# A change to a kernel

A Trainium2 kernel in raw Bass. Each change is traced through the code before it is run; then its result is given, and at the end why.

## The inputs

From the reference program:

~~~python
D_MODEL = 1024
BATCH = 1
SEQ = 512
DEPTH = 1
HEAD_DIM = 64
N_BRANCHES = 4
BRANCH_WIDTH = D_MODEL // 4
A_HEADS = BRANCH_WIDTH // HEAD_DIM
A_PATTERNS = ((128, 1), (512, 4), (2048, 16))
A_BLOCK = 128
B_HEADS = BRANCH_WIDTH // HEAD_DIM
B_LATENT = D_MODEL // 16
IDX_HEADS = 8
IDX_DIM = 32
TOPK_MAX = 256
TOPK_DIV = 4
Q_BLOCK = 128
C_HEADS = 4
C_KEY_DIM = 32
C_VAL_DIM = BRANCH_WIDTH // C_HEADS
C_GATE_RANK = 16
C_GATE_TAU = 16.0
C_CHUNK = 64
D_HEADS = 4
D_HEAD_SIZE = BRANCH_WIDTH // D_HEADS
D_DECAY_RANK = 16
D_ICLR_RANK = 16
D_GATE_RANK = 32
D_GN_EPS = 64e-5
D_IN_WIDTH = 3 * BRANCH_WIDTH + D_DECAY_RANK + D_ICLR_RANK + D_GATE_RANK
RPB_BUCKETS = 32
RPB_MAX_DIST = 2048
RPB_HEADS = A_HEADS + B_HEADS
MOE_GROUPS = 4
MOE_PER_GROUP = 8
MOE_EXPERTS = MOE_GROUPS * MOE_PER_GROUP
MOE_TOPK = 2
MOE_HIDDEN = 256
DN_ALPHA = (2 * DEPTH) ** 0.25
DN_BETA = (8 * DEPTH) ** -0.25
LN_EPS = 1e-5
IN_WIDTH = sum(w for _, w in IN_SPLITS)
DEPTH_2 = 2
GRID_W = 64
def setup_inputs(seed=0):
    out = dict(first_inputs(seed))
    for name, value in second_inputs(seed + 1).items():
        if name != "x":
            out[name + "_2"] = value
    return out
def setup_inputs(seed=0):
    import zlib
    import numpy as np
    out = dict(_drawn_inputs(seed))
    spreads = {}
    factors = {'b_kv_gain': 3.473,
     'c_norm_gain': 3.212,
     'd_w2': 3.517,
     'd_a0': 3.596,
     'd_k_k': 8.0,
     'd_k_a': 3.297,
     'd_gn_w': 4.162,
     'd_gn_b': 8.0,
     'router_g_bias': 6.278,
     'router_e_bias': 6.493,
     'norm_mem_g_2': 8.0,
     'ret_norm_g_2': 6.73,
     'pool_scale_2': 4.256,
     'na_q_norm_g_2': 8.0,
     'na_k_norm_g_2': 8.0,
     'na_rpb_2': 56.615,
     'mem_q_norm_g_2': 8.0,
     'mem_k_norm_g_2': 8.0,
     'norm_ffn_g_2': 2.965}
    for name, (base, spread) in spreads.items():
        noise = np.random.default_rng([zlib.crc32(name.encode()), seed]).standard_normal(out[name].shape)
        drawn = base * np.exp(spread * noise) if base else spread * noise
        out[name] = __import__('jax').numpy.asarray(drawn.astype(out[name].dtype))
    for name, factor in factors.items():
        out[name] = (out[name] * factor).astype(out[name].dtype)
    return out
~~~

## The kernel

This version passes the check below. Parts that the changes do not touch are left out, as marked.

~~~python
import math
from contextlib import ExitStack, contextmanager
import numpy as np
import concourse.bass as bass
from concourse import mybir
F32 = mybir.dt.float32
F32R = mybir.dt.float32r
ALU = mybir.AluOpType
ACT = mybir.ActivationFunctionType
AX = mybir.AxisListType
SEQ, D, FF, LAYERS, EXPERTS = 512, 1024, 2816, 2, 32
KT = D // 128
# ... lines 13 to 22 left out
MOE_CHUNKS = 3
# ... lines 24 to 26 left out
OVERFLOW = 2 * (-(-(2 * SEQ // (ROWS + 1)) // 2))
BASE_PASSES, OVER_PASSES = EXPERTS // 2, OVERFLOW // 2
PASSES = BASE_PASSES + OVER_PASSES
PASS_KINDS = ["base", "base"] + (OVER_PASSES - 1) * ["base", "over", "base"] + ["over"]
PASS_ORDER = [(kind, PASS_KINDS[:n].count(kind)) for n, kind in enumerate(PASS_KINDS)]
PASS_CHUNKS = 6
# ... lines 33 to 59 left out
class Order:
    def __init__(self, engine, sem):
        self.engine, self.sem, self.n = engine, sem, 0
    def __call__(self, instruction):
        instruction.then_inc(self.sem, 1)
        self.n += 1
        self.engine.wait_ge(self.sem, self.n)
class Stream:
    def __init__(self, nc, ctx, dram):
        self.dram = dram
        self.raw = ctx.enter_context(nc.sbuf_tensor("w_raw", [128, SLOTS, CHUNK], F32))
        self.hi = self.lo = None
        self.zero = ctx.enter_context(nc.sbuf_tensor("w_zero", [128, 1], F32))
        self.loaded = [ctx.enter_context(nc.semaphore(f"w_loaded{s}")) for s in range(SLOTS)]
        self.rounded = ctx.enter_context(nc.semaphore("w_rounded"))
        self.split = ctx.enter_context(nc.semaphore("w_split"))
        self.used = ctx.enter_context(nc.semaphore("w_used"))
# ... lines 77 to 116 left out
    def subtract(self, engine, upto=None):
        upto = self.to_split if upto is None else upto
        for c in range(self.n_split, upto):
            s = c % SLOTS
            engine.wait_ge(self.rounded, self.turn + (c + 1))
            engine.tensor_tensor(self.lo[:, s, :], self.raw[:, s, :], self.hi[:, s, :].bitcast(F32),
                                 ALU.subtract).then_inc(self.split, 1)
        self.n_split = upto
    def take(self, pe, n=1):
        c, b = divmod(self.blocks, 16)
        assert b + n <= 16
# ... lines 128 to 157 left out
class EarlyGates:
    def __init__(self, k, nc, ctx, first_chunk, tiles, banks, out):
        self.k, self.first, self.tiles, self.banks, self.out = k, first_chunk, tiles, banks, out
        self.loaded = [ctx.enter_context(nc.semaphore(f"gate_w_loaded{s}")) for s in range(2)]
        self.x_in = ctx.enter_context(nc.semaphore("gate_x_in"))
        self.made = ctx.enter_context(nc.semaphore("gate_made"))
        self.copied = ctx.enter_context(nc.semaphore("gate_copied"))
        self.stored = [ctx.enter_context(nc.semaphore(f"gate_stored{s}")) for s in range(2)]
# ... lines 166 to 203 left out
    def end(self, sp):
        assert self.n_stored == self.tiles
        for s in self.stored:
            sp.wait_ge(s, 8 * self.tiles)
    def check(self):
        assert self.n_copied == self.tiles and self.blocks == KT * self.tiles
@contextmanager
def stage(k, *names, drained=False):
    nc = k.nc
    with ExitStack() as ctx:
        sems = [ctx.enter_context(nc.semaphore(n)) for n in names]
# ... lines 215 to 221 left out
def memory(k, **shapes):
    with ExitStack() as ctx:
        out = []
        for name, shape in shapes.items():
# ... lines 226 to 229 left out
            out.append(ctx.enter_context(k.nc.sbuf_tensor(f"{name}_{k.tensors}", [128, *shape], dt)))
# ... lines 231 to 435 left out
def merge(k, scale_residual, x_dram, early, early_dram, tail):
    ws = k.ws
    late = [u for u in range(4 * KT) if u not in early]
    with memory(k, yh=("r", KT, SEQ), yl=("r", KT, SEQ), mh=("r", KT, SEQ), ml=("r", KT, SEQ), sig=(2, SEQ),
# ... lines 440 to 443 left out
        assert ws.blocks % 16 == 0 and (KT * len(late) + 8 * KT) % 16 == 0
# ... lines 445 to 636 left out
def attention(k, units, outs, probt, strip_loads=(), gates=None, kept=None):
    steps = len(units) // 2
    assert all(a["rows"] == slice(0, 64) and b["rows"] == slice(64, 128) and a["cols"] == b["cols"] and a["n"] == b["n"]
# ... lines 640 to 642 left out
    assert all(u["bias"] is not None or u["scale"] == 1.0 for u in units)
# ... lines 644 to 1273 left out
    before = lambda c, n: SETS * (c // 2) + n
# ... lines 1275 to 1463 left out
                            step(last)
                elif n == 7:
                    last = dve.tensor_copy(ln["s2"][:, :, :], four(bank[2][:, :]))
                elif n <= 11:
                    last = dve.tensor_tensor(ln["x"], ln["x"], four(bank[0][:, :]), ALU.add)
                elif n == 12:
                    last = dve.tensor_copy(ln["rr"].rearrange("p (h v) -> p h v", h=4)[:, 0:4:2, :],
                                           bank[1][:, 0:128].rearrange("p (h v) -> p h v", h=2))
                elif n == 13:
                    last = dve.tensor_copy(ln["uu"], bank[3][:, 0:256])
                else:
                    b = bank[2][:, 0:128].rearrange("p (a t) -> p a t", a=2)
                    if c:
                        step(dve.tensor_tensor(z[:, :, :], z[:, :, :], b, ALU.add))
                    else:
                        step(dve.tensor_copy(z[:, :, :], b))
                    step(dve.tensor_scalar(z[:, 0, :], z[:, 0, :], zs[:, 0, c:c + 1], None, ALU.mult))
                    last = dve.tensor_scalar(z[:, 1, :], z[:, 1, :], zs[:, 1, c:c + 1], None, ALU.mult)
                last.then_inc(taken[c % 2], 1)
def moe(k, gain1, bias1, gain2, bias2):
    ws = k.ws
    c0 = FIRST_CHUNKS - EARLY_CHUNKS
    expert0 = FIRST_CHUNKS
    assert ws.n_loaded == c0 and ws.n_split == c0 and ws.blocks == 16 * c0
    ws.skipped, ws.limit = EARLY_CHUNKS + EXPERTS * MOE_CHUNKS, None
    ws.plan(0)
    ws.to_load = c0 + SLOTS
    ident, ones, up, numbers = const(k, "ident"), const(k, "ones"), const(k, "up"), const(k, "count")
    route_bias = k.mats1[:, 512:548]
    four = lambda name: const(k, name).rearrange("p (q e) -> p q e", q=4)
    norm_names = norm_programs(k, k.res, gain1, bias1, k.eps[:, 0:1], True, (None,) * 5, out=k.res)[0]
    with memory(k, ring=(RING - RELOADED - 4, CHUNK), work=(13 * SEQ,), xt=(3, KT * 128), xtm=(4, D),
                router=(KT, 36), lg=(4, 36), pick=(4, 4), m=(4, 8), le=(4, 32), wide=(4, 32), hot=(2, 4, 32),
                gates=(2, 4), mask=(4, 32), rank=(4, 32), per=(4, 32), cmp=(OVERFLOW, 32), at=(8, 8),
                slot=(2, PASSES), weight_row=(MOE_CHUNKS, OVERFLOW), stats=(4, 12), moments=(4, 4), ids=("i", 2, PASSES),
                weight_ids=("i", MOE_CHUNKS, OVERFLOW)) as (
            ring, work, xt, xtm, router, lg, pick, m, le, wide, hot, gates, mask, rank, per, cmp, at, slot,
            weight_row, stats, moments, ids, weight_ids), \
            stage(k, "router_in", "logits_ready", "exp_ready", "best_ready", "rows_turned", "rows_out", "rows_stored",
                  "mask_ready", "ranks_ready", "places_ready", "slots_ready", "weights_placed", "ids_ready", "vector_order",
                  *(f"chunk_in{n}" for n in range(RING)), "g_used", "x_cleared",
                  "x_turned", "x_low", "x_high", "silu_ready", "mixed", "turned",
                  "turned_copied", "y_ready", "y_low", "y_high", "picked_in0", "picked_in1", "picked_in2", "picked_in3", "summed_y",
                  "rstd_done", "normed", "back_turned", "res_ready", "res_ready2", "tail_square_used", "tail_log_ready", "squared_rows", "params_in", *norm_names, drained=True) as (
                block, router_in, logits_ready, exp_ready, best_ready, rows_turned, rows_out, rows_stored,
                mask_ready, ranks_ready, places_ready, slots_ready, weights_placed, ids_ready, order,
                chunk_in0, chunk_in1, chunk_in2, chunk_in3, chunk_in4, chunk_in5, chunk_in6, chunk_in7, chunk_in8,
                chunk_in9, chunk_in10, chunk_in11, chunk_in12, chunk_in13, chunk_in14, chunk_in15, chunk_in16, g_used, x_cleared,
                x_turned, x_low, x_high, silu_ready, mixed, turned,
                turned_copied, y_ready, y_low, y_high, picked_in0, picked_in1, picked_in2, picked_in3, summed_y,
                rstd_done, normed, back_turned, res_ready, res_ready2, square_used, log_ready, squared_rows, params_in, *norm_sems):
        nrm = work[:, :].rearrange("p (a n) -> p a n", n=SEQ)
        norm = norm_programs(k, k.res, gain1, bias1, k.eps[:, 0:1], True,
                             (nrm[:, 0:2, :], nrm[:, 0:3, :], nrm[:, 3, :], nrm[:, 4, :], nrm[:, 5:13, :]),
                             out=k.res)[1]
        half_of_res = lambda a: k.res[:, 4 * a:4 * a + 4, :].rearrange("p a n -> p (a n)")
        slots = [ws.raw[:, 0, :], ws.raw[:, 1, :], *(k.before_halves[:, n, :] for n in range(RELOADED)),
                 *(ring[:, n, :] for n in range(RING - RELOADED - 4)), half_of_res(0), half_of_res(1)]
        assert len(slots) == RING
        chunk_in = [chunk_in0, chunk_in1, chunk_in2, chunk_in3, chunk_in4, chunk_in5, chunk_in6, chunk_in7, chunk_in8,
                    chunk_in9, chunk_in10, chunk_in11, chunk_in12, chunk_in13, chunk_in14, chunk_in15, chunk_in16]
        over_in = k.over_in
        number = lambda b, part, side: PASS_CHUNKS * b + 2 * part + side
        buffer_of = lambda b, part, side: number(b, part, side) % RING
        gathered, scattered = k.gathered, k.scattered
        picked_in = [picked_in0, picked_in1, picked_in2, picked_in3]
        x_rows = [work[:, D * s:D * s + D] for s in range(3)]
        y_rows = [work[:, D * s:D * s + D] for s in (3, 4)]
        small = [work[:, 5 * D + 256 * s:5 * D + 256 * s + 256] for s in range(6)]
        silu, mid, hid = small[0:2], small[2:4], small[4:6]
        first_y = [ring[:, 2, 0:D], ring[:, 2, D:2 * D], x_rows[0], x_rows[1]]
        second_y = [ring[:, 0, 0:D], ring[:, 0, D:2 * D], ring[:, 1, 0:D], ring[:, 1, D:2 * D]]
        row_hot = [work[:, 3 * D + 128 * n:3 * D + 128 * n + 128] for n in range(8)]
        block_hot = [work[:, 4 * D + PASSES * n:4 * D + PASSES * n + PASSES] for n in range(8)]
        squares = [work[:, D * n:D * n + D].rearrange("p (t n) -> p t n", n=128) for n in (2, 3)]
        halves = [slice(0, SEQ), slice(SEQ, 2 * SEQ)]
        tile = lambda t: slice(128 * t, 128 * t + 128)
        side_rows = [slice(ROWS * s, ROWS * s + ROWS) for s in range(2)]
        columns_of = lambda t, side: slice(128 * t + ROWS * side, 128 * t + ROWS * side + ROWS)
        column = [n if kind == "base" else BASE_PASSES + n for kind, n in PASS_ORDER]
        def wait_chunk(engine, b, part, side):
            kind, n = PASS_ORDER[b]
            if kind == "over":
                engine.wait_ge(over_in[2 * part + side], 16 * (n + 1))
            else:
                own = number(b, part, side)
                loads = sum(PASS_ORDER[c // PASS_CHUNKS][0] == "base" for c in range(own % RING, own + 1, RING))
                engine.wait_ge(chunk_in[own % RING], 16 * loads)
        def wait_used(engine, c):
            b, part = c // PASS_CHUNKS, c % PASS_CHUNKS // 2
            if part < 2:
                engine.wait_ge(g_used, 2 * b + part + 1)
            else:
                engine.wait_ge(y_ready, 2 * b + 2)
        def wait_released(engine, b, part, side):
            if number(b, part, side) >= RING:
                wait_used(engine, number(b, part, side) - RING)
        @block.sync
        def _(sp):
            def load(b, part):
                for side in range(2):
                    wait_released(sp, b, part, side)
                    e = PASS_ORDER[b][1] + BASE_PASSES * side
                    n = buffer_of(b, part, side)
                    sp.dma_start(slots[n], ws.dram[expert0 + MOE_CHUNKS * e + part, :, :]).then_inc(chunk_in[n], 16)
            sp.dma_start(router[:, :, :], k.dram["router"]).then_inc(router_in, 16)
            base = [(b, part) for b in range(PASSES) if PASS_ORDER[b][0] == "base" for part in range(MOE_CHUNKS)]
            early = [p for p in base if number(*p, 1) < RING - 2]
            assert base[:len(early)] == early
            for b, part in early:
                load(b, part)
            for q in range(4):
                sp.wait_ge(rows_out, 2 * q + 2)
                sp.dma_start(k.rows_dram[128 * q:128 * q + 128, :], xtm[:, q, :]).then_inc(rows_stored, 16)
            sp.wait_ge(rows_turned, 8)
            for b, part in base[len(early):]:
                load(b, part)
            for slot_of_raw in range(SLOTS):
                wait_used(sp, max(range(slot_of_raw, PASSES * PASS_CHUNKS, RING)))
            ws.load(sp)
            for s in range(2):
                sp.wait_ge(scattered[s], 16 * ((PASSES + 1 - s) // 2))
            for q in range(4):
                for p, y in ((0, first_y), (1, second_y)):
                    r = SEQ * p + 128 * q
                    sp.dma_start(y[q], k.picked_dram[r:r + 128, :]).then_inc(picked_in[q], 16)
            ws.to_load = c0 + SLOTS + 1
            ws.load(sp)
            sp.dma_start(k.par2[:, :], k.dram["params2"][0, :, :]).then_inc(params_in, 16)
            sp.wait_ge(params_in, 16)
        @block.gpsimd
        def _(pool):
            weight_rows = ws.dram.rearrange("c p n -> (c p) n")
            def gather(b):
                if b < 3:
                    if b == 0:
                        pool.wait_ge(x_cleared, 1)
                        pool.wait_ge(ids_ready, 1)
                        pool.wait_ge(rows_stored, 64)
                else:
                    pool.wait_ge(x_turned, 2 * b - 4)
                pool.indirect_dma_start(x_rows[b % 3], None, k.rows_dram,
                                        bass.IndirectOffsetOnAxis(ids[:, 0, column[b]:column[b] + 1], 0),
                                        bounds_check=SEQ - 1, oob_is_err=False).then_inc(gathered[b % 3], 16)
            def load_over(b):
                for part in range(MOE_CHUNKS):
                    for side in range(2):
                        wait_released(pool, b, part, side)
                        o = PASS_ORDER[b][1] + OVER_PASSES * side
                        pool.indirect_dma_start(slots[buffer_of(b, part, side)], None, weight_rows,
                                                bass.IndirectOffsetOnAxis(weight_ids[:, part, o:o + 1], 0),
                                                bounds_check=128 * (expert0 + MOE_CHUNKS * EXPERTS) - 1,
                                                oob_is_err=False).then_inc(over_in[2 * part + side], 16)
            def scatter(b):
                pool.wait_ge(y_low, b + 1)
                pool.wait_ge(y_high, b + 1)
# ... lines 1620 to 1633 stand in the diff
        @block.tensor
        def _(pe):
            norm["tensor_start"](pe, *norm_sems)
            pe.wait_ge(router_in, 16)
            for t in range(KT):
                norm["tensor"](pe, t, *norm_sems)
                for q in range(4):
                    last = pe.matmul(k.bank[4 + q][:, 0:36], k.res[:, t, tile(q)], router[:, t, :], start=t == 0,
                                     stop=t == KT - 1)
            last.then_inc(logits_ready, 1)
            for n in range(8):
                if n >= 2:
                    pe.wait_ge(rows_out, n - 1)
                for t in range(4):
                    last = pe.transpose(k.bank[2 + n % 2][:, tile(t)], k.res[:, 4 * (n % 2) + t, tile(n // 2)], ident)
                last.then_inc(rows_turned, 1)
            pe.wait_ge(mask_ready, 1)
            for q in range(4):
                for r in range(q):
                    pe.matmul(k.bank[0][:, 32 * q:32 * q + 32], ones, mask[:, r, :], start=r == 0, stop=False)
                pe.matmul(k.bank[0][:, 32 * q:32 * q + 32], up, mask[:, q, :], start=q == 0, stop=True)
            for q in range(4):
                last = pe.matmul(k.bank[1][:, 0:32], ones, mask[:, q, :], start=q == 0, stop=q == 3)
            last.then_inc(ranks_ready, 1)
            pe.wait_ge(places_ready, 2)
            for n in range(8):
                last = pe.matmul(k.bank[4][:, 0:PASSES], row_hot[n], block_hot[n], start=n == 0, stop=n == 7)
            last.then_inc(slots_ready, 1)
            def gate_up(b):
                out = k.bank[b % 2]
                for part in range(2):
                    for side in range(2):
                        wait_chunk(pe, b, part, side)
                    pe.wait_ge((x_low, x_high)[part], b + 1)
                    for t in range(4 * part, 4 * part + 4):
                        for side in range(2):
                            g = slots[buffer_of(b, part, side)]
                            last = pe.matmul(out[side_rows[side], :], xt[:, b % 3, columns_of(t, side)],
                                             g[:, SEQ * (t % 4):SEQ * (t % 4) + SEQ], start=t == 0, stop=t == KT - 1)
                    last.then_inc(g_used, 1)
            def turn_rows(b):
                pe.wait_ge(gathered[b % 3], 16 * (b // 3 + 1))
                if b:
                    pe.wait_ge(x_low, b)
                    pe.wait_ge(x_high, b)
                for half in range(2):
                    for t in range(4):
                        last = pe.transpose(k.bank[2 + half][:, tile(t)], x_rows[b % 3][:, tile(4 * half + t)], ident)
                    last.then_inc(x_turned, 1)
            def down(b):
                pe.wait_ge(turned_copied, b + 1)
                for side in range(2):
                    wait_chunk(pe, b, 2, side)
                if b:
                    pe.wait_ge(y_low, b)
                    pe.wait_ge(y_high, b)
                for half in range(2):
                    for u in range(2):
                        for side in range(2):
                            d = slots[buffer_of(b, 2, side)]
                            last = pe.matmul(k.bank[4 + half][side_rows[side], :], hid[b % 2][:, columns_of(u, side)],
                                             d[:, D * u + SEQ * half:D * u + SEQ * half + SEQ], start=u == 0,
                                             stop=u == 1)
                    last.then_inc(y_ready, 1)
            def turn_hidden(b):
                pe.wait_ge(mixed, b + 1)
                for u in range(2):
                    last = pe.transpose(k.bank[6][:, tile(u)], mid[b % 2][:, tile(u)], ident)
                last.then_inc(turned, 1)
            turn_rows(0)
            turn_rows(1)
            for b in range(PASSES):
                gate_up(b)
                if b:
                    down(b - 1)
                if b + 2 < PASSES:
                    turn_rows(b + 2)
                turn_hidden(b)
            down(PASSES - 1)
            def sum_squares(q):
# ... lines 1714 to 1719 left out
            for q in range(4):
                pe.wait_ge(normed, q + 1)
                if q == 0:
                    pe.wait_ge(y_low, PASSES)
                    pe.wait_ge(y_high, PASSES)
# ... lines 1725 to 1732 left out
        def _(act):
# ... lines 1734 to 1757 left out
            for b in range(PASSES):
# ... lines 1759 to 1762 left out
                if b + 2 < PASSES:
                    rows_low(b + 2)
            y_out_low(PASSES - 1)
# ... lines 1766 to 1797 left out
        def _(dve):
# ... lines 1799 to 1838 left out
            count, over, upto, base = (per[:, j, :] for j in range(4))
            rk, ob, ex, turn, row, blk, side, spans = (at[:, j, :] for j in range(8))
# ... lines 1841 to 1849 left out
            step(dve.tensor_reduce(over, held_by, AX.X, ALU.add))
            step(dve.tensor_tensor_scan(upto, ones[:, 0:32], over, 0.0, ALU.mult, ALU.add))
            step(dve.scalar_tensor_tensor(base, upto, EXPERTS - 1.0, over, ALU.add, ALU.subtract))
# ... lines 1853 to 1859 left out
            for of, out in ((base, ob), (numbers[:, 0:32], ex)):
# ... lines 1861 to 1873 left out
            step(dve.tensor_scalar(side, blk, float(BASE_PASSES), None, ALU.is_ge))
            step(dve.tensor_scalar(spans, blk, float(EXPERTS), None, ALU.is_ge))
            step(dve.tensor_tensor(row, row, spans, ALU.subtract))
            step(dve.tensor_scalar(spans, blk, float(EXPERTS + OVER_PASSES), None, ALU.is_ge))
            step(dve.tensor_tensor(row, row, side, ALU.add))
            step(dve.scalar_tensor_tensor(blk, side, -float(BASE_PASSES), blk, ALU.mult, ALU.add))
            step(dve.tensor_tensor(row, row, spans, ALU.add))
            step(dve.scalar_tensor_tensor(blk, spans, -float(OVER_PASSES), blk, ALU.mult, ALU.add))
# ... lines 1882 to 1886 left out
            held = work[:, 4 * D:4 * D + 8 * PASSES].rearrange("p (b e) -> p b e", e=PASSES)
            step(dve.tensor_tensor(held, first(PASSES), spread8(blk, PASSES), ALU.is_equal))
            dve.tensor_tensor(held, held, spread8(const(k, "ids"), PASSES), ALU.mult).then_inc(places_ready, 1)
            dve.wait_ge(slots_ready, 1)
            step(dve.tensor_scalar(slot[:, 0, :], k.bank[4][:, 0:PASSES], float(NOWHERE), None, ALU.add))
# ... lines 1892 to 1917 left out
            for b in range(PASSES):
# ... lines 1919 to 1922 left out
                if b + 2 < PASSES:
# ... lines 1924 to 1926 left out
            y_out_high(PASSES - 1)
# ... lines 1928 to 1944 left out
def prepare(k, i, par, eps, pj, rv, nv, mk, mv, work, lgam, bias_dram):
# ... lines 1946 to 1948 left out
    assert ws.blocks == 16 * chunk0 and ws.to_split == chunk0 + 12
# ... lines 1950 to 1963 left out
    with memory(k, made=(2, 512), tab=(60,), rcol=(4,), region=(4 * n_pad,), memh=("r", KT, 256),
# ... lines 1965 to 1968 left out
        half_names, halves = halve_programs(k, lambda t: par("mix", t), lambda engine, t: None)
        with stage(k, "mats_in", "mem_in", "tables_in", "strips_in", "share_in", "tab_in", "sel_in0", "sel_in1",
# ... lines 1971 to 1984 left out
            def select_rows(engine, c):
                engine.dma_start(made[64:96, c % 2, :], k.dram["na_rows"][:, 512 * c:512 * c + 512]).then_inc(
# ... lines 1987 to 2360 left out
def merge_and_feed_forward(k, gain, next_gain, eps, next_params, out):
# ... lines 2362 to 2365 left out
    with memory(k, ha=("r", nf, SEQ), hb=("r", nf, SEQ)) as (fh, fl):
        yh, yl, mh, ml = fh[:, 0:KT, :], fh[:, KT:2 * KT, :], fl[:, 0:KT, :], fl[:, KT:2 * KT, :]
        sig, part, silu = k.yb[:, 0:3, :], k.yb[:, 3:5, :], k.yb[:, 5:7, :]
# ... lines 2369 to 2380 left out
        assert ws.blocks % 16 == 0 and 10 * units % 16 == 0
# ... lines 2382 to 2387 left out
        with stage(k, "gate_ready", "gate_scaled", "sigmoid_ready", "branch_ready", "banks_free", "branch_rounded",
# ... lines 2389 to 2399 left out
            halves = halve_programs(k, gain, lambda engine, t: engine.wait_ge(out_added, t + 1))[1]
            next_halves = halve_programs(k, next_gain, lambda engine, t: engine.wait_ge(down_added, t + 1))[1]
# ... lines 2402 to 2480 left out
                act.wait_ge(tile_done, KT)
                act.dma_start(k.par2[:, :], next_params).then_inc(params_in, 16)
                for j in range(nf):
                    round_until(at_rows + 16 * j + KT)
                    act.wait_ge(act_scaled, j + 1)
                    act.activation(silu[:, j % 2, :], silu[:, j % 2, :], ACT.Silu).then_inc(silu_ready, 1)
                    act.wait_ge(lin_read, j + 1)
                    act.activation(fh[:, j, :], mid, ACT.Copy).then_inc(row_rounded, 1)
                if out is None:
                    act.preload_act_table_set("natural_log_exp_and_others")
                    act.wait_ge(params_in, 16)
                for t in range(KT):
                    round_until(at_down + nf * (t + 1))
                    if out is None:
                        next_halves["scalar"](act, t, *next_sems)
                        end_root["scalar"](act, t, *end_sems)
                if out is None:
                    end_root["scalar_end"](act, *end_sems)
            @block.vector
            def _(dve):
                step = Order(dve, order)
                def scale_gate(u):
                    dve.wait_ge(gate_ready, u + 1)
                    dve.tensor_tensor(sig[:, u % 3, :], k.bank[u % 4][:, :], k.rstd, ALU.mult).then_inc(gate_scaled, 1)
                for t in range(KT):
                    dve.wait_ge(branch_rounded, t + 1)
                    dve.tensor_tensor(yl[:, t, :], k.yb[:, t, :], yh[:, t, :].bitcast(F32), ALU.subtract).then_inc(
                        branch_split, 1)
                dve.wait_ge(branch_split, KT)
                scale_gate(0)
                scale_gate(1)
                for dt in range(KT):
                    for n in range(4):
                        u = 4 * dt + n
                        if u + 2 < units:
                            scale_gate(u + 2)
                        dve.wait_ge(sigmoid_ready, u + 1)
                        dve.wait_ge(branch_ready, u + 1)
                        dve.tensor_tensor(part[:, 0 if n == 0 else 1, :], sig[:, u % 3, :], k.bank[4 + u % 4][:, :],
                                          ALU.mult).then_inc(banks_free, 1)
                        dve.wait_ge(banks_free, u + 1)
                        if n == 3:
                            step(dve.tensor_tensor(mh[:, dt, :], part[:, 0, :], part[:, 1, :], ALU.add))
                        if n:
                            step(dve.tensor_tensor(part[:, 0, :], part[:, 0, :], part[:, 1, :], ALU.add))
                    dve.tensor_tensor(ml[:, dt, :], part[:, 0, :], mh[:, dt, :].bitcast(F32), ALU.subtract).then_inc(
                        merged, 1)
                    dve.wait_ge(merged, dt + 1)
                for dt in range(KT):
                    w_out["vector"](dve, dt, *out_sems)
                    root["vector"](dve, dt, *root_sems)
                    halves["vector"](dve, dt, *tile_sems)
                dve.wait_ge(rstd_ready, 1)
                for j in range(nf):
                    dve.wait_ge(act_ready, j + 1)
                    dve.tensor_tensor(silu[:, j % 2, :], ffn_bank(j, 0)[:, :], k.rstd, ALU.mult).then_inc(act_scaled, 1)
                    dve.wait_ge(lin_ready, j + 1)
                    dve.wait_ge(silu_ready, j + 1)
                    dve.tensor_tensor(mid, silu[:, j % 2, :], ffn_bank(j, 1)[:, :], ALU.mult).then_inc(lin_read, 1)
                    dve.wait_ge(row_rounded, j + 1)
                    dve.tensor_tensor(fl[:, j, :], mid, fh[:, j, :].bitcast(F32), ALU.subtract).then_inc(halved, 1)
                    dve.wait_ge(halved, j + 1)
                if out is None:
                    dve.wait_ge(params_in, 16)
                for dt in range(KT):
                    down["vector"](dve, dt, *down_sems)
                    if out is None:
                        end_root["vector"](dve, dt, *end_sems)
                        next_halves["vector"](dve, dt, *next_sems)
def drain_weights(k, c0):
    ws = k.ws
    end = c0 + LAYERS * LAYER_CHUNKS
    with stage(k) as (block,):
        @block.sync
        def _(sp):
            for c in (end + 1, end + 2):
                sp.wait_ge(ws.loaded[c % SLOTS], 16 * (c // SLOTS + 1))
def build(nc, dram):
    with ExitStack() as ctx:
        k = Kernel(nc, dram)
        k.bank = [ctx.enter_context(nc.psum_tensor(f"bank{b}", [128, 512], F32)) for b in range(8)]
        k.ws = Stream(nc, ctx, dram["weights"])
        k.gathered = [ctx.enter_context(nc.semaphore(f"gathered{n}")) for n in range(3)]
        k.over_in = [ctx.enter_context(nc.semaphore(f"over_in{n}")) for n in range(PASS_CHUNKS)]
        k.scattered = [ctx.enter_context(nc.semaphore(f"scattered{n}")) for n in range(2)]
        k.res, k.consts, k.par1, k.par2, k.mats1, k.mats2, k.eps = ctx.enter_context(memory(
            k, res=(KT, SEQ), consts=(KEPT,), par1=(P1_COLS,), par2=(P2_COLS,), mats1=(548,), mats2=(256,), eps=(6,)))
        k.bias_once = nc.dram_tensor("distance_bias_once", (8, 1024), F32, kind="Internal").ap()
        bias_dram = nc.dram_tensor("distance_bias", (8, 128, 1024), F32, kind="Internal").ap()
        k.rows_dram = nc.dram_tensor("token_rows", (SEQ, D), F32, kind="Internal").ap()
        k.picked_dram = nc.dram_tensor("picked_rows", (2 * SEQ, D), F32, kind="Internal").ap()
        grid_dram = nc.dram_tensor("grid_bias", (60, 4096), F32, kind="Internal").ap()
        gate_dram = nc.dram_tensor("early_gates", (len(EARLY), 128, SEQ), F32, kind="Internal").ap()
        k.gates = EarlyGates(k, nc, ctx, PROJECT_CHUNKS, len(EARLY),
                             [7 if 7 <= j < 10 else 6 + j % 2 for j in range(len(EARLY))], gate_dram)
        k.ws.limit = PROJECT_CHUNKS
        k.rstd = k.mats1[:, 0:SEQ]
        with halves_of_activations(k), memory(k, yb=(KT, SEQ), first_consts=(CONSTS - KEPT,)) as (k.yb, k.first_consts):
            with memory(k, pj=(T1_TILES, SEQ), av=(4, 256), cv=(4, 256)) as (pj, av, cv):
                with halves_of_weights(k), memory(k, rows=(1024,), tab=(8,), bias_rows=(1024,)) as (
                        rows, tab, bias_rows):
                    project(k, T1_TILES, pj, [(av, 256), (cv, 256)], first=split_start(k),
                            aside=distance_bias(k, bias_dram, rows, tab, bias_rows))
                k.ws.blocks, k.ws.skipped = 16 * PROJECT_CHUNKS, EARLY_CHUNKS
                k.ws.limit = FIRST_CHUNKS - EARLY_CHUNKS
                with memory(k, whole_x=(KT, SEQ), gate_rows=(2, SEQ)) as (k.gates.x, k.gates.rows):
                    mixers_ab(k, pj, av, bias_dram)
                    mixer_c(k, pj, cv)
                    tail = mixer_d(k, pj, av, cv)
                    k.gates.check()
            with halves_of_weights(k):
                merge(k, ALPHA, k.dram["xT"], EARLY, gate_dram, tail)
        with memory(k, before_halves=(RELOADED, CHUNK)) as k.before_halves:
            pass
        ctx.enter_context(halves_of_weights(k))
        par = lambda n, j: k.par1[:, P1[n] + j:P1[n] + j + 1]
        moe(k, lambda t: par("ln_g", t), lambda t: par("ln_b", t), lambda t: par("ln_g", 8 + t),
            lambda t: par("ln_b", 8 + t))
        ctx.enter_context(halves_of_activations(k))
        c0 = k.ws.blocks // 16
        for i in range(LAYERS):
            layer(k, i, grid_dram, k.dram["outT"] if i == LAYERS - 1 else None)
            assert k.ws.blocks == 16 * (c0 + (i + 1) * LAYER_CHUNKS)
        drain_weights(k, c0)
def fm_blocks(w):
    k, f = w.shape
    return w.reshape(k // 128, 128, f // 128, 128).transpose(2, 0, 1, 3).reshape(-1, 128, 128)
def tm_blocks(w):
    k, f = w.shape
    return w.reshape(k // 128, 128, f // 128, 128).transpose(0, 2, 1, 3).reshape(-1, 128, 128)
def first_gates(gate, branch):
    g, b = gate_and_branch(gate, branch)
    return g[EARLY].reshape(-1, 128, 128), merge_blocks(gate, branch, EARLY)
def gate_and_branch(gate, branch):
    g = gate.reshape(8, 128, 4, 8, 128).transpose(3, 2, 0, 1, 4).reshape(32, 8, 128, 128)
    b = branch.reshape(4, 2, 128, 8, 128).transpose(3, 0, 1, 2, 4).reshape(32, 2, 128, 128)
    return g, b
def merge_blocks(gate, branch, early=()):
    g, b = gate_and_branch(gate, branch)
    return np.concatenate([(g if what == "gate" else b)[u] for what, u in merge_order(early)])
def pair_blocks(a, b):
    x = fm_blocks(a).reshape(-1, 8, 128, 128)
    y = fm_blocks(b).reshape(-1, 8, 128, 128)
    return np.stack([x, y], axis=1).reshape(-1, 128, 128)
def weight_stream(v):
    w = v["w_in"][0]
    off = dict(aq=0, ak=256, av=512, bq=768, ckv=1024, iq=1088, ik=1344, iw=1376, cq=1384, ck=1512, cv=1640,
               ca=1896, cg=1912, dr=2168, dk=2424, dv=2680, dw=2936, da=2952, dg=2968, gate=3000)
    def cols(name, n):
        return w[:, off[name]:off[name] + n]
    low = np.zeros((D, 128), np.float32)
    low[:, 0:16] = cols("dw", 16)
    low[:, 32:48] = cols("da", 16)
    low[:, 64:96] = cols("dg", 32)
    low[:, 96:112] = cols("ca", 16)
    low[:, 112:120] = cols("iw", 8)
    fm = np.concatenate([cols("aq", 256), cols("ak", 256), cols("bq", 256), cols("iq", 256), cols("ckv", 64),
                         cols("ckv", 64)] + [cols("ik", 32)] * 4 + [low, cols("cq", 128), cols("ck", 128),
                         cols("cg", 256), cols("dr", 256), cols("dk", 256), cols("dv", 256)], axis=1)
    early, rest = first_gates(cols("gate", 4 * D), v["w_branch"][0])
    parts = [fm_blocks(fm), tm_blocks(cols("av", 256)), tm_blocks(cols("cv", 256)), np.zeros((8, 128, 128), np.float32),
             early, rest, fm_blocks(v["w_out"][0])]
    for e in range(EXPERTS):
        parts.append(tm_blocks(np.concatenate([v["moe_w_gate"][0, e], v["moe_w_up"][0, e]], axis=1)))
        parts.append(tm_blocks(v["moe_w_down"][0, e]))
    for l in range(LAYERS):
        w2 = v["w_in_2"][l]
# ... lines 2648 to 2656 left out
    assert s.shape[0] == 16 * (CHUNKS + SPARE)
# ... lines 2658 to 2783 left out
def kernel(**inputs):
# ... lines 2785 to 2788 left out
    dram = {k: nc.dram_tensor(k, x.shape, F32, kind="ExternalInput").ap() for k, x in arrays.items()}
    dram["outT"] = nc.dram_tensor("outT", (128, 8, SEQ), F32, kind="ExternalOutput").ap()
# ... lines 2791 to 2794 left out
~~~

## The check

Each version is built for the chip and then run in the instruction-level simulator with its race detector on. The run must end, and the outputs must be finite and agree with the reference within bounds. A version can fail by a data race, a semaphore race, a deadlock, NaN or inf, wrong values, a read of memory that it has not written, or a refusal by the build. The simulator fills memory that was never written with NaN and refuses most reads of bytes that still belong to an earlier tile.

## Change 1, to the kernel above

~~~diff
--- before.py
+++ after.py
@@ -1620,14 +1620,17 @@
                 pool.indirect_dma_start(k.picked_dram, bass.IndirectOffsetOnAxis(ids[:, 1, column[b]:column[b] + 1], 0),
                                         y_rows[b % 2], None, bounds_check=2 * SEQ - 1,
                                         oob_is_err=False).then_inc(scattered[b % 2], 16)
+            assert all(kind == "base" for kind, _ in PASS_ORDER[:3])
             for b in range(3):
                 gather(b)
             pool.wait_ge(weights_placed, 1)
+            for b in range(3, 5):
+                gather(b)
             for b in range(PASSES):
-                if b + 3 < PASSES:
-                    gather(b + 3)
-                if b + 2 < PASSES and PASS_ORDER[b + 2][0] == "over":
-                    load_over(b + 2)
+                if b + 5 < PASSES:
+                    gather(b + 5)
+                if b + 3 < PASSES and PASS_ORDER[b + 3][0] == "over":
+                    load_over(b + 3)
                 scatter(b)
             pool.wait_ge(g_used, 2 * PASSES)
             ws.divide(pool)
~~~

### Trace

1. The diff has one hunk, in the Pool program of `moe`.
 - A build-time assert on `PASS_ORDER[:3]` is added.
 - `gather(3)` and `gather(4)` move ahead of the loop, after `weights_placed`. They touch `x_rows[0]`, `x_rows[1]`, `gathered[0]` and `gathered[1]`.
 - The loop issues `gather(b + 5)` instead of `gather(b + 3)`.
 - The loop issues `load_over(b + 3)` instead of `load_over(b + 2)`. This touches ring slots and `over_in[0..5]`, all before `scatter(b)`.

2. Constants. `side_rows` fills 128 partitions from two sides, so ROWS = 64. 1024 // 65 = 15, so OVERFLOW = 16, OVER_PASSES = 8 and PASSES = 24. The over passes are 3, 6, ..., 21 and 23. Names `chunk_in0..16` give RING = 17. Passes 0, 1 and 2 are base, so the assert holds.

3. Coverage. Gathers are 0-2, 3-4, then 5..23 for b = 0..18: each once. Over loads are issued at b = 0, 3, ..., 18 and 20: eight in all, none skipped.

4. Can an early gather overwrite rows still being read? `pool.wait_ge(x_turned, 2 * b - 4)` travels inside `gather`. Gather 3 waits for 2 (turn 0), gather 4 for 4 (turn 1), gather 5 for 6 (turn 2), gather 23 for 42 (turn 20). Each is the last reader of slot b % 3. That turn had waited for the previous `gathered[b % 3]` count, so those increments are ordered too.

5. Does a gather wait hang Pool before `scatter(b)`? Gather b+5 needs turn b+2, in PE trip b after `gate_up(b)` and `down(b - 1)`. `down(b - 1)` needs `y_low`, `y_high` >= b-1, thus output of pass b-2. Its `y_rows` slot was last used by pass b-4, whose scatter is already issued. At b = 0, turn 2 follows `gate_up(0)`, whose chunks come from sync. The bodies of `rows_low` and `y_out_low` are left out; the printed calls place `rows_low(b + 2)` in trip b. No printed cycle appears.

6. Does `load_over(b + 3)` hang? Its numbers minus 17 are 6b+1 .. 6b+6. At b = 0 these are chunks 1..6: `g_used` >= 1, 2, 2, `y_ready` >= 2 twice, then `g_used` >= 3. The hardest are `down(b)` and part 0 of `gate_up(b + 1)`, both in PE trip b+1. `down(b)` needs output b-1, which reuses the buffer of scatter b-3. `gate_up(b + 1)` uses loads issued by b-2 or sync loads. Neither needs `scatter(b)`. At b = 20, chunks 121..126 need `down(20)` and `gate_up(21)`, whose loads were issued at b = 18. Progress continues.

7. Could a weight load hit live bytes? `wait_released` stands before every DMA. Pass 3 goes to slots 1..6, freed by the waits above; a used chunk had also landed. `weight_ids` are read only after `weights_placed`. Rows skipped by the bounds check retain the same predecessor chunk as before.

8. Can `over_in` increments mix? For passes three apart, load 6 releases chunks 19..24. Chunk 19 demands `g_used` >= 7, which follows the PE wait on `over_in` for pass 3; parts 1 and 2 follow likewise. These close.

9. Passes 21 and 23 are only two apart. Issued at b = 20, load 23 with c = 0, 1, 2 waits on `g_used` 41, 42, 42: `gate_up(20)`. The PE wait `over_in[0] >= 112` belongs to `gate_up(21)` and is not ordered before it. So the eighth load may be in flight beside the seventh; the Trainium skill warns that two DMAs sharing one semaphore in flight can pass a wait early. In the old order, `scatter(20)` preceded load 23 and covered c = 0..3. Yet c = 4 and 5 had only `y_ready` 42 and `g_used` 43, while their waits for pass 21 sit in `down(21)`. That shape therefore existed on two semaphores and is widened here to three more. It does not close by a line.

10. How near is it? Load 21 is issued two Pool trips before load 23, and each pass moves several MiB-scale chunks. The old overlap on c = 4, 5 had the same two-trip distance. Early satisfaction would need the seventh load still unfinished while engines of the eighth finish.

11. Tail: `scatter(23)` and `g_used` 48 remain, and `scattered` totals are unchanged.

12. Weighing: data order and progress hold through `x_turned` and `wait_released`. The riskiest new access is load 23 on `over_in[0..2]`; no line orders it, although the passing kernel carried the same pattern on `over_in[4..5]`. A pass is the likelier forecast, with a semaphore race as the main alternative.

Verdict before the run: it passes the check (chance of passing: 73 in 100).

### Result

The version failed with a semaphore race.

~~~text
SemaphoreRace: PE (I-7434) waits for semaphore $108 over_in0 >= 112, which can be met by Pool (I-6188) (incremented it to 112) and also by Pool (I-6222) (incremented it to 128): on hardware the wait may pass after either.
~~~

## Trying a fix

Step 9 found this: `load_over(b + 3)` at b = 20 issues pass 23, whose increment takes `over_in0` to 128, unordered against PE's wait for 112 in `gate_up(21)`. Each load must follow the preceding over pass's use; a wait inside `load_over` covers all six semaphores.

~~~diff
--- before.py
+++ after.py
@@ -1610,4 +1610,7 @@
                     for side in range(2):
                         wait_released(pool, b, part, side)
+                        if PASS_ORDER[b][1]:
+                            previous = PASS_ORDER.index(("over", PASS_ORDER[b][1] - 1))
+                            wait_used(pool, number(previous, part, side))
                         o = PASS_ORDER[b][1] + OVER_PASSES * side
                         pool.indirect_dma_start(slots[buffer_of(b, part, side)], None, weight_rows,
~~~

Load 23 now follows `g_used` 43 or 44, or `y_ready` 44, all raised after PE's waits on pass 21. For passes three apart the added waits ask for nothing later than existing ones. The new risk is a deadlock before `scatter(20)`: `down(21)` needs output 20, whose row buffer likely waits only for scatter 18, already issued. No count or space changes, so a pass is likely. Chance of passing: 88 in 100.

The patched version passed the check.

The run confirms that with the added waits the check raises nothing, and that no deadlock arises before `scatter(20)`; the patched version was not run on a chip. The patch cures the fault and keeps the whole change. It gives up an overlap: `scatter(20)` now stands behind `down(21)`, through `y_ready` 44, where 43 would already follow both PE waits. The claim about the row buffer of output 20 rested on left-out lines.

## Why change 1 failed

For a wait for at least a count, an increment that it did not count is safe when it is ordered after the wait, or after the increments that the wait counted. The message applies that rule, and load 23's increment of `over_in0` met neither condition; by the same recount neither did those of `over_in[1]` and `over_in[2]`, while `over_in[3]` stayed ordered by its wait for `y_ready` 42.

In the passing kernel the first condition held on `over_in[0..3]`. `scatter(20)` waits for `y_low` and `y_high` of pass 20. Those need `down(20)`, which PE issues after `gate_up(21)` and its waits.

The Trainium skill on DMA says why a chip is harmed: two DMAs in flight on one semaphore can fill the count before the first has landed, so PE could read an unlanded chunk of pass 21. No chip run shows it (not run).

The trace in hindsight. Step 9 reached the fault and wrote that it "does not close by a line". Steps 10 and 12 then discounted it. Step 10 argued from distance in trips, yet a duration orders nothing, and the skill page that step 9 recalled asks for one semaphore per in-flight slot. Step 12 leaned on `over_in[4]` and `over_in[5]` in the passing kernel.

For those two no printed line orders load 23's increments after PE's waits there either. The check did not object. That silence was no evidence for `over_in[0]`, which had an ordering through `scatter(20)` and lost it. The patched version orders `over_in[4]` and `over_in[5]` as well, by waiting for `down(21)`.

Step 9's own line, `scatter(20)` before load 23 in the old order, was enough to forecast the race.

To carry over. When a DMA that shares a completion semaphore is issued earlier, check the closest pair of uses, here the irregular last two over passes, for a wait proving that the consumer passed the earlier count, or that the increments it counts have all landed. Do not let trip distance or a similar unflagged pair stand in for that wait.
